# A change to a kernel

A Trainium2 kernel in Tile. Each change is traced through the code before it is run; then its result is given, and at the end why.

## The reference

~~~python
import math
import jax, jax.numpy as jnp
from jax import lax
import numpy as np
D_MODEL = 2048
BATCH = 1
SEQ = 256
DEPTH = 2
N_HEADS = 8
N_KV_HEADS = 2
HEAD_DIM = 128
GQA_GROUP = N_HEADS // N_KV_HEADS
ATTN_WIDTH = N_HEADS * HEAD_DIM
KV_WIDTH = N_KV_HEADS * HEAD_DIM
Q_BLOCK = 128
ROPE_THETA = 10000.0
ROPE_PAIRS = HEAD_DIM // 4
N_FOURIER_GROUPS = 8
FOURIER_GROUP_CH = 128
FOURIER_WIDTH = N_FOURIER_GROUPS * FOURIER_GROUP_CH
OFF_Q = 0
OFF_K = OFF_Q + ATTN_WIDTH
OFF_V = OFF_K + KV_WIDTH
OFF_F = OFF_V + KV_WIDTH
OFF_GA = OFF_F + FOURIER_WIDTH
OFF_GF = OFF_GA + D_MODEL
IN_WIDTH = OFF_GF + D_MODEL
D_FF = 5632
CONV_W = 3
N_META = 16
GRID_W = 64
NORM_EPS = 1e-6
kernel_name = "hybrid_gqa_fourier_convffn_encoder"
def _rmsnorm(x, g):
    xf = x.astype(jnp.float32)
    y = xf * lax.rsqrt(jnp.mean(xf * xf, axis=-1, keepdims=True) + NORM_EPS)
    return (y * g.astype(jnp.float32)).astype(x.dtype)
def _rope_half(x, cos, sin):
    x1, x2 = jnp.split(x, 2, axis=-1)
    c = cos[:, None, :]
    s = sin[:, None, :]
    return jnp.concatenate([x1 * c - x2 * s, x1 * s + x2 * c], axis=-1)
def _rope_2d(x, cos_r, sin_r, cos_c, sin_c):
    half = HEAD_DIM // 2
    return jnp.concatenate([_rope_half(x[..., :half], cos_r, sin_r),
                            _rope_half(x[..., half:], cos_c, sin_c)], axis=-1)
def _attend_block(qb, k, v):
    scale = 1.0 / math.sqrt(HEAD_DIM)
    s = jnp.einsum('bqkgd,bskd->bkgqs', qb, k, preferred_element_type=jnp.float32) * scale
    p = jax.nn.softmax(s, axis=-1).astype(v.dtype)
    return jnp.einsum('bkgqs,bskd->bqkgd', p, v)
def _dwconv3_centred(u, w, b):
    up = jnp.pad(u, ((0, 0), (1, 1), (0, 0)))
    return up[:, :-2] * w[0] + up[:, 1:-1] * w[1] + up[:, 2:] * w[2] + b
def setup_inputs(seed: int = 0) -> dict:
    key = jax.random.key(seed)
    ks = jax.random.split(key, 16)
    f32 = jnp.float32
    n = lambda k, shape, fan_in: jax.random.normal(k, shape, f32) * (fan_in ** -0.5)
    return {
        "x": jax.random.normal(ks[0], (BATCH, SEQ, D_MODEL), f32),
        "meta_tokens": jax.random.normal(ks[1], (N_META, D_MODEL), f32),
        "norm_mix": 1.0 + 0.05 * jax.random.normal(ks[2], (DEPTH, D_MODEL), f32),
        "norm_ffn": 1.0 + 0.05 * jax.random.normal(ks[3], (DEPTH, D_MODEL), f32),
        "w_in": n(ks[4], (DEPTH, D_MODEL, IN_WIDTH), D_MODEL),
        "b_gate": 0.02 * jax.random.normal(ks[5], (DEPTH, 2 * D_MODEL), f32),
        "q_norm": 1.0 + 0.05 * jax.random.normal(ks[6], (DEPTH, HEAD_DIM), f32),
        "k_norm": 1.0 + 0.05 * jax.random.normal(ks[7], (DEPTH, HEAD_DIM), f32),
        "w_attn_br": n(ks[8], (DEPTH, ATTN_WIDTH, D_MODEL), ATTN_WIDTH),
        "w_four": n(ks[9], (DEPTH, FOURIER_WIDTH, D_MODEL), FOURIER_WIDTH),
        "w_out": n(ks[10], (DEPTH, D_MODEL, D_MODEL), D_MODEL),
        "w_up": n(ks[11], (DEPTH, D_MODEL, 2 * D_FF), D_MODEL),
        "w_conv": n(ks[12], (DEPTH, CONV_W, D_FF), CONV_W),
        "b_conv": 0.02 * jax.random.normal(ks[13], (DEPTH, D_FF), f32),
        "w_down": n(ks[14], (DEPTH, D_FF, D_MODEL), D_FF),
    }
def reference(x, meta_tokens, norm_mix, norm_ffn, w_in, b_gate, q_norm, k_norm,
              w_attn_br, w_four, w_out, w_up, w_conv, b_conv, w_down):
    B, n_tok, D = x.shape
    ROWS = n_tok // GRID_W
    L = n_tok + N_META
    n_blocks = n_tok // Q_BLOCK
    f32 = jnp.float32
    rows = jnp.repeat(jnp.arange(ROWS, dtype=f32), GRID_W)
    cols = jnp.tile(jnp.arange(GRID_W, dtype=f32), ROWS)
    zeros_meta = jnp.zeros((N_META,), f32)
    pos_r = jnp.concatenate([zeros_meta, rows])
    pos_c = jnp.concatenate([zeros_meta, cols])
    inv_freq = 1.0 / (ROPE_THETA ** (jnp.arange(ROPE_PAIRS, dtype=f32) / ROPE_PAIRS))
    ang_r = pos_r[:, None] * inv_freq[None, :]
    ang_c = pos_c[:, None] * inv_freq[None, :]
    cos_r, sin_r = jnp.cos(ang_r).astype(x.dtype), jnp.sin(ang_r).astype(x.dtype)
    cos_c, sin_c = jnp.cos(ang_c).astype(x.dtype), jnp.sin(ang_c).astype(x.dtype)
    meta = jnp.broadcast_to(meta_tokens.astype(x.dtype)[None], (B, N_META, D))
    h_stream = jnp.concatenate([meta, x], axis=1)
    for i in range(DEPTH):
        h = _rmsnorm(h_stream, norm_mix[i])
        proj = h @ w_in[i]
        q = proj[..., OFF_Q:OFF_K].reshape(B, L, N_HEADS, HEAD_DIM)
        k = proj[..., OFF_K:OFF_V].reshape(B, L, N_KV_HEADS, HEAD_DIM)
        v = proj[..., OFF_V:OFF_F].reshape(B, L, N_KV_HEADS, HEAD_DIM)
        f = proj[..., OFF_F:OFF_GA]
        gates = proj[..., OFF_GA:] + b_gate[i]
        g_attn = jax.nn.sigmoid(gates[..., :D])
        g_four = jax.nn.sigmoid(gates[..., D:])
        q = _rope_2d(_rmsnorm(q, q_norm[i]), cos_r, sin_r, cos_c, sin_c)
        k = _rope_2d(_rmsnorm(k, k_norm[i]), cos_r, sin_r, cos_c, sin_c)
        q = q.reshape(B, L, N_KV_HEADS, GQA_GROUP, HEAD_DIM)
        o_meta = _attend_block(q[:, :N_META], k, v).reshape(B, N_META, ATTN_WIDTH)
        q_blocks = q[:, N_META:].reshape(B, n_blocks, Q_BLOCK, N_KV_HEADS, GQA_GROUP, HEAD_DIM)
        q_blocks = jnp.moveaxis(q_blocks, 1, 0)
        o_real = lax.map(lambda qb: _attend_block(qb, k, v), q_blocks)
        o_real = jnp.moveaxis(o_real, 0, 1).reshape(B, n_tok, ATTN_WIDTH)
        attn = jnp.concatenate([o_meta, o_real], axis=1)
        a_br = attn @ w_attn_br[i]
        fg = f.reshape(B, L, N_FOURIER_GROUPS, FOURIER_GROUP_CH).astype(jnp.float32)
        fr = jnp.fft.fft2(fg, axes=(1, 3), norm="ortho").real.astype(x.dtype)
        s_br = fr.reshape(B, L, FOURIER_WIDTH) @ w_four[i]
        merged = g_attn * a_br + g_four * s_br
        h_stream = h_stream + merged @ w_out[i]
        h2 = _rmsnorm(h_stream, norm_ffn[i])
        up = h2 @ w_up[i]
        u_gate = _dwconv3_centred(up[..., :D_FF], w_conv[i], b_conv[i])
        u_val = up[..., D_FF:]
        h_stream = h_stream + (jax.nn.silu(u_gate) * u_val) @ w_down[i]
    return h_stream[:, N_META:]
_drawn_inputs = setup_inputs
def setup_inputs(seed=0):
    import zlib
    import numpy as np
    out = dict(_drawn_inputs(seed))
    spreads = {}
    factors = {'b_gate': 8.0, 'q_norm': 8.0, 'k_norm': 8.0, 'b_conv': 4.121}
    for name, (base, spread) in spreads.items():
        noise = np.random.default_rng([zlib.crc32(name.encode()), seed]).standard_normal(out[name].shape)
        drawn = base * np.exp(spread * noise) if base else spread * noise
        out[name] = __import__('jax').numpy.asarray(drawn.astype(out[name].dtype))
    for name, factor in factors.items():
        out[name] = (out[name] * factor).astype(out[name].dtype)
    return out
~~~

## The kernel

This version passes the check below. Parts that the changes do not touch are left out, as marked.

~~~python
import math
from contextlib import ExitStack
import numpy as np
import concourse.bass as bass
import concourse.tile as tile
from concourse import mybir
from concourse._compat import with_exitstack
F32 = mybir.dt.float32
F32R = mybir.dt.float32r
AF = mybir.ActivationFunctionType
ALU = mybir.AluOpType
AX = mybir.AxisListType
P = 128
D = 2048
NM = 16
SEQ = 256
T = NM + SEQ
DEPTH = 2
KT = D // P
# ... lines 20 to 22 left out
NG = 8
DFF = 5632
FT = DFF // P
EPS = 1e-6
ROPE_THETA = 10000.0
GRID_W = 64
CW = 4
MG = 2
FF_SPLIT = (24, 20)
SETS = (12, 8)
NQ = sum(SETS)
KS = 2 * NQ
# ... lines 35 to 51 stand in the diff
    return tuple((t[:-1], int(t[-1])) for t in text.split())
BRANCH_ORDER = (
    _branch("ga0 ga1 ga2 ga3 gf0 gf1 s0 gf2 a0 s1 gf3 a1 s2 ga4 a2 s3 gf4 a3"),
    _branch("s4 a4 ga5 gf5 s5 a5 ga6 gf6 s6 a6 ga7 gf7 s7 a7"),
)
HC = 64
HC1 = HC + 1
TH = T // 2 + 2
BLK = ((0, 16), (16, 144), (144, 272))
C_COS, C_SIN, C_MASK = 0, T, 2 * T
C_ID = 3 * T
# ... lines 63 to 67 left out
P_NM = 0
P_NF = P_NM + DEPTH * KT
P_BG = P_NF + DEPTH * KT
# ... lines 71 to 73 left out
P_CB = P_CW + DEPTH * 3 * FT
P_N = P_CB + DEPTH * FT
def _constants():
# ... lines 77 to 101 left out
    br = np.zeros((NM, 2, TH))
    br[0:9, 0] = cl[128:137, :TH]
    br[9:16, 1] = sl[129:136, :TH]
    br = np.tile(br.reshape(NM, 2 * TH), (NG, 1))
    gm = (np.arange(P)[:, None] // NM == np.arange(NG)[None, :]).astype(np.float64)
    consts = np.concatenate([cos, sin, mask, eye, cc, sc, br, gm], 1).astype(f32)
    bmat = np.concatenate([b0, b1], 1).astype(f32)
    return np.ascontiguousarray(consts), np.ascontiguousarray(bmat)
def _consts_fold():
# ... lines 111 to 119 left out
    gm = (np.arange(P)[:, None] // 32 == np.arange(CW)[None, :]).astype(np.float64)
    for r in range(2 * NG):
        g, m = r % NG // 2, r % 2
        sg[r, g, m] = sa[r, m] = (-1.0) ** c / math.sqrt(P)
        gq[r, g] = 1.0
    a = np.concatenate([two(cc), two(sc), sa.reshape(P, -1), gq, gm], 1)
    return np.ascontiguousarray(a.astype(np.float32)), np.ascontiguousarray(sg.reshape(P, -1)[:2 * NG].astype(np.float32))
# ... lines 127 to 133 stand in the diff
    psum = ctx.enter_context(tc.tile_pool(name="psum", bufs=4, space=bass.MemoryType.PSUM))
# ... lines 135 to 140 stand in the diff
        def g(w, mg, k0, k1):
            return [(w[l, mg, c], CW) for c in range(k0 // CW, k1 // CW)]
        if l == 0:
            f01 = [g(w_in, IN_F + i, 0, KT) for i in range(2)]
            order.append(((l, "f01"), [ch for pr in zip(*f01) for ch in pr]))
            for i in range(2, 4):
                order.append(((l, "f", i), g(w_in, IN_F + i, 0, KT)))
        order.append(((l, "k", 0), g(w_in, IN_K, 0, KT)))
        order.append(((l, "v", 0), g(w_in, IN_V, 0, KT)))
        for i in range(4):
            order.append(((l, "q", i), g(w_in, IN_Q + i, 0, KT)))
            if l == 1 and i == 1:
                order.append(((l, "f4"), [(fw[kt], CW) for kt in range(KT)]))
        for half in range(2):
            for kind, j in BRANCH_ORDER[half]:
                w, off, n = {"ga": (w_in, IN_GA, KT), "gf": (w_in, IN_GF, KT), "s": (w_four, 0, 8), "a": (w_abr, 0, 8)}[kind]
                chs = [(fw[KT + 2 * j + c], CW) for c in range(2)] if (l, kind) == (1, "s") else g(w, off + j, 0, n)
                order.append(((l, kind, j), chs))
            for mg in range(8):
                order.append(((l, "o", half, mg), g(w_out, mg, 8 * half, 8 * half + 8)))
        k0 = 0
# ... lines 162 to 168 stand in the diff
            k0 += n
# ... lines 170 to 176 stand in the diff
    chunks, folded, mix, summed = [], set(), {}, {}
    t, done = 0, 0
    for key, chs in order:
        for j, ch in enumerate(chs):
            n = 0
            if key[0] == 1 and key[1] in ("t", "ug", "uv"):
                n = due(t) - done
# ... lines 184 to 192 stand in the diff
            if key[:2] == (0, "s"):
                folded.add(len(chunks))
            chunks.append(ch)
    st = {"raw": 0, "fetch": 0, "next": 0, "grp": 0}
    raws, splits = {}, {}
    RAW, LOOK = 4, 2
    def load_raw(i):
        src, n = chunks[i]
        assert i not in summed or summed[i] in ready_sums
# ... lines 202 to 207 left out
    todo, ready_sums = [], set()
    def advance(upto):
        while st["raw"] < min(upto + RAW + 2 * (upto > first_mix), len(chunks)):
            load_raw(st["raw"])
            st["raw"] += 1
        while st["fetch"] < min(upto, len(chunks)):
            i = st["fetch"]
            if i in folded:
                todo.append((i, lambda i=i: fold_w(i)))
# ... lines 217 to 232 left out
            splits[i] = tuple(wp.tile([P, CW, MG * P], F32R, tag=t, name=f"{t}{i}") for t in ("wh", "wl"))
# ... lines 234 to 243 left out
    def push(gen, wait=0):
        shadow.append([wait, gen])
    slow = [0, None, 0]
# ... lines 247 to 262 left out
    def until(hold, flag):
        while flag not in hold:
            step(True)
# ... lines 266 to 274 left out
    def group(key, rhs, width, tag="mm"):
        k, chs = order[st["grp"]]
        assert k == key, (k, key)
        st["grp"] += 1
        nm = "_".join(str(v) for v in key)
        ps = [psum.tile([P, 512], F32, tag=tag, name=f"ps_{nm}_{m}") for m in range(MG)]
        nk = CW * len(chs)
        for j in range(len(chs)):
            for _ in range(mix.get((key, j), 0)):
                next(st["products"])
            h, lo = next_split()
            cm = [(c, m) for c in range(CW) for m in range(MG)]
            if j == len(chs) - 1:
                cm.sort(key=lambda v: v[1])
            for n, (c, m) in enumerate(cm):
                kt = CW * j + c
                x = rhs(kt)
                sl = slice(m * P, (m + 1) * P)
                o = ps[m][:, :width]
                if len(x) == 1:
                    ab = x[0]
                    o2 = ps[m][:, :2 * width].rearrange("p (r n) -> p r n", r=2)
                    nc.tensor.matmul(o2, h[:, c, sl], ab, start=kt == 0, stop=False)
                    nc.tensor.matmul(o, lo[:, c, sl], ab[:, 0, :], start=False, stop=kt == nk - 1)
                else:
                    a, b = x
                    nc.tensor.matmul(o, h[:, c, sl], a, start=kt == 0, stop=False)
                    nc.tensor.matmul(o, h[:, c, sl], b, start=False, stop=False)
                    nc.tensor.matmul(o, lo[:, c, sl], a, start=False, stop=kt == nk - 1)
                if n % 2:
                    step()
                    pump()
        return ps
# ... lines 308 to 314 left out
    def four_group(key, fr, x64, w64, evac):
# ... lines 316 to 323 left out
        for m in range(MG):
            sl = slice(m * P, (m + 1) * P)
            ps = [psum.tile([P, 512], F32, tag="mm", name=f"ps_s{m}{e}") for e in range(2)]
            for j in range(2):
                h, lo = ws[j]
                for c in range(2):
                    kt = 2 * j + c
# ... lines 331 to 344 left out
        ps = [psum.tile([P, 512], F32, tag="mm", name=f"ps_f01_{m}") for m in range(2 * MG)]
        pss += [ps[:MG], ps[MG:]]
        for kt in range(KT // CW * 2 * CW):
# ... lines 348 to 377 left out
    XT = per.tile([P, KT, T], F32, name="XT")
    xf = per.tile([P, KT * 2 * T + 8], F32R, name="xHL")
    xHL = xf[:, :KT * 2 * T].rearrange("p (k r t) -> p k r t", k=KT, r=2)
    xH, xL = xHL[:, :, 0, :], xHL[:, :, 1, :]
    prm = per.tile([P, P_N], F32, name="prm")
# ... lines 383 to 397 left out
    small = ctx.enter_context(tc.tile_pool(name="small", bufs=4))
# ... lines 399 to 403 left out
    for c0, c1 in ((0, 1), (1, 2), (2, 4)):
# ... lines 405 to 423 left out
    ident = cst[:, C_ID:C_ID + P]
# ... lines 425 to 438 left out
    def norm_sum(m):
# ... lines 440 to 443 left out
        else:
            nc.vector.tensor_tensor(acc, acc, sq, op=ALU.add)
# ... lines 446 to 448 left out
    def prefold(pool):
        src = [w_fl[k] for k in range(KT)] + [w_four[1, j, c] for j in range(NG) for c in range(2)]
        outs = {}
        for j in range(len(src) + 1):
# ... lines 453 to 455 left out
            if j:
                nc.sync.dma_start(fw[j - 1], outs.pop(j - 1))
            yield 15
            if j < len(src):
                o = pool.tile([P, CW, MG * P], F32, tag="pfo", name=f"pfo{j}", bufs=2)
                for q, op in ((0, ALU.add), (1, ALU.subtract)):
                    for c in range(2):
                        half = (lambda t_, e: t_[:, 2 * c:2 * c + 2, e * P:(e + 1) * P]) if j < KT else (lambda t_, e: t_[:, 2 * e + c])
                        tc.keep_in_program_order(nc.vector.tensor_tensor(half(o, q), half(a, 0), half(a, 1), op=op))
                        yield 3
                outs[j] = o
# ... lines 467 to 492 stand in the diff
        nc.vector.tensor_copy(am, _rep(acc[:, 0:NM], P // NM))
        lhs = (am.rearrange("p a b -> p (a b)"), acc[:, 16:144], acc[:, 144:272])
        if gap:
            yield gap
        ps = psum.tile([P, 512], F32, tag="aux", name="ps_nst")
        for i in range(3):
            nc.tensor.transpose(ps[:, i * P:(i + 1) * P], lhs[i], ident)
        ms = small.tile([P, 3], F32, tag="ms", name="ms")
        nc.vector.tensor_reduce(ms, ps[:, 0:3 * P].rearrange("p (i n) -> p i n", i=3), axis=AX.X, op=ALU.add)
        nc.vector.tensor_scalar(ms, ms, 1.0 / D, EPS, op0=ALU.mult, op1=ALU.add)
# ... lines 503 to 507 left out
        for i, (a, b) in enumerate(BLK):
            nc.vector.tensor_scalar(dg[:, a:b], mask[:, a:b], tok[:, i:i + 1], None, op0=ALU.mult)
        yield 2
        pb = psum.tile([P, 512], F32, tag="aux", name="ps_nb")
# ... lines 512 to 514 left out
        nc.vector.tensor_tensor(tok2, tok, tok, op=ALU.mult)
        holder["tok2"] = tok2
    xr = lambda lo: (lambda kt: (xH[:, kt, lo:T], xL[:, kt, lo:T]))
    slow[1] = weight_sums()
    for l in range(DEPTH):
        last = l == DEPTH - 1
        lo = 14 if last else 0
        lo2 = 16 if last else 0
        W, W2 = T - lo, T - lo2
        hold = {}
        with tc.tile_pool(name=f"mix{l}", bufs=1) as mp:
# ... lines 526 to 530 left out
            def o1_tiles():
                for n, t in ((AHn, "aH"), (ALn, "aL")):
                    t_ = mp.tile([P, n], F32R, tag=t, name="o1" + t)
# ... lines 534 to 545 left out
            def f_evac(i, ps):
                ft = rt("ft")
# ... lines 548 to 566 left out
            def f_chan(i):
# ... lines 568 to 574 left out
                if i == 3:
# ... lines 576 to 583 left out
                    for q in range(4):
                        rows = slice(32 * q, 32 * q + 32)
# ... lines 586 to 659 left out
            NS, NA = 8, 5
            def fold_setup():
# ... lines 662 to 664 left out
                for k in range(NS):
                    t_, q = (hA, k) if k < NA else (hB, k - NA)
# ... lines 667 to 745 left out
            def folded_chan(E):
# ... lines 747 to 777 left out
                for q in range(4):
                    rows = slice(32 * q, 32 * q + 32)
# ... lines 780 to 803 left out
            def swap(hp):
                qs = rt("qs")
# ... lines 806 to 828 left out
            def kstats():
# ... lines 830 to 846 left out
                qs = swap(kp)
# ... lines 848 to 884 left out
            def q_stage(i, qp, qsq):
                kv, j = i // 2, i % 2
                sl = slice(2 * j, 2 * j + 2)
                if j == 0:
                    qvs.append(small.tile([P, 9], F32, tag="qv", name="qv"))
                    qsms.append(small.tile([P, 2, 4, NM], F32, tag="sqm", name="sqm", bufs=2))
                qv, qsm = qvs[kv], qsms[kv]
                qs = swap(qp)
# ... lines 893 to 918 left out
            def attention(kv, rq):
# ... lines 920 to 929 left out
                def scores(item):
                    if item is None:
                        lh, ll, rcol = qmh, qml, rq[:, 8:9]
                    else:
                        h, i = item
                        c0, c1 = BLK[1 + i]
# ... lines 936 to 958 left out
                def transposed(item, pn):
                    pt = psum.tile([P, 512], F32, tag="aux", name="ps_pt")
# ... lines 961 to 971 left out
                    else:
                        h, i = item
                        c0, c1 = BLK[1 + i]
# ... lines 975 to 1013 left out
            for i in range(4):
# ... lines 1015 to 1017 left out
                if last:
                    if i in (0, 2):
                        until(hold, "vt" if i == 0 else "fold")
                        for t_, n in ((qH, "q1"), (qL, "q2")):
                            t_.append(mp.tile([P, 4, T], F32R, tag=n + "ab"[i // 2], name=n))
                elif i == 0:
                    until(hold, "vt")
                    until(hold, "fold")
                    for t_, n in ((qH, "q1"), (qL, "q2")):
                        t = mp.tile([P, NH, T], F32R, tag=n, name=n)
                        t_ += [t[:, 0:4], t[:, 4:8]]
                if last and i == 1:
                    until(hold, "ahead")
                    with tc.manual_schedule(engines={mybir.EngineType.DVE}):
                        ps = group((l, "q", i), xr(lo), W)
                        with tc.manual_schedule(engines={mybir.EngineType.Activation}):
                            qq = head_evac(ps, prm[:, P_QN + l:P_QN + l + 1], "qp", lo)
                            folded_f(slots, E)
                    o1_tiles()
                    push(folded_chan(E), 1)
                push(q_stage(i, *qq), 1)
            def gate(kind, i):
                ps = group((l, kind, i), xr(lo), W)
                th = rt("th")
                boff = 2 * KT * l + (0 if kind == "ga" else KT)
                for m in range(MG):
                    u = th[:, m, lo:T]
                    nc.vector.tensor_tensor(u, ps[m][:, :W], rstdB[:, lo:T], op=ALU.mult)
                    bcol = bgh[:, boff + 2 * i + m:boff + 2 * i + m + 1]
                    nc.scalar.activation(u, u, AF.Tanh, bias=bcol, scale=0.5)
                return th
            tha, thf, w64s = {}, {}, []
# ... lines 1050 to 1056 stand in the diff
                    elif kind == "gf":
                        w64s.append(split_w64(l, i))
                        thf[i] = gate("gf", i)
                    elif kind == "s":
                        def s_evac(m, ps, th=thf[i]):
                            e, o = (mp.tile([P, TH], F32, tag=t, name=t) for t in ("se", "so"))
                            for a, p_ in ((e, ps[0]), (o, ps[1])):
                                nc.scalar.copy(a, p_[:, TH:2 * TH])
                                nc.vector.tensor_tensor(a, p_[:, :TH], a, op=ALU.add)
                            sp = mp.tile([P, T], F32, tag="sp", name="sp", bufs=2)
                            nc.vector.tensor_tensor(sp[:, 0:TH], e, o, op=ALU.add)
                            nc.vector.tensor_tensor(sp[:, TH:T], e[:, T - TH:0:-1], o[:, T - TH:0:-1], op=ALU.subtract)
                            t_ = th[:, m, lo:T]
                            nc.vector.scalar_tensor_tensor(t_, t_, 1.0, sp[:, lo:T], op0=ALU.add, op1=ALU.mult)
                        four_group((l, "s", i), fr, x64, w64s.pop(0), s_evac)
                    else:
                        if mH is None:
# ... lines 1074 to 1076 left out
                            mH = mHf[:, :8 * T].rearrange("p (k t) -> p k t", k=8)
                            mL = mLf[:, :8 * T].rearrange("p (k t) -> p k t", k=8)
                        ps = group((l, "a", i), lambda kt: (qH[kt // 4][:, kt % 4, lo:T], qL[kt // 4][:, kt % 4, lo:T]), W)
                        for m in range(MG):
                            k = 2 * j + m
                            t_, h_ = tha[i][:, m, lo:T], mH[:, k, lo:T]
                            nc.vector.scalar_tensor_tensor(t_, t_, 1.0, ps[m][:, :W], op0=ALU.add, op1=ALU.mult)
# ... lines 1084 to 1090 stand in the diff
                        mt = 2 * mg + m
                        nc.vector.scalar_tensor_tensor(XT[:, mt, lo:T], ps[m][:, :W], 0.5, XT[:, mt, lo:T], op0=ALU.mult, op1=ALU.add)
                        if half == 1:
                            norm_in(mt, P_NF + l * KT)
        with tc.tile_pool(name=f"ffn{l}", bufs=1) as fp:
            hold = {}
            push(norm_stats(hold), 8)
            if not last:
                push(prefold(fp), 8)
            def conv_gate(i):
                ps = group((l, "ug", i), xr(lo), W)
                until(hold, "tok2")
                cs = []
                for m in range(MG):
                    mt = 2 * i + m
                    wc = lambda t: prm[:, P_CW + (l * 3 + t) * FT + mt:P_CW + (l * 3 + t) * FT + mt + 1]
                    bc = prm[:, P_CB + l * FT + mt:P_CB + l * FT + mt + 1]
                    u = fp.tile([P, T], F32, tag="u", name="u", bufs=3)
                    nc.vector.tensor_tensor(u[:, lo:T], ps[m][:, :W], rstdB[:, lo:T], op=ALU.mult)
                    cv = fp.tile([P, T], F32, tag="cv", name="cv", bufs=4)
                    nc.scalar.activation(cv[:, lo2:T], u[:, lo2:T], AF.Identity, bias=bc, scale=wc(1))
                    a = max(lo2, 1)
                    nc.vector.scalar_tensor_tensor(cv[:, a:T], u[:, a - 1:T - 1], wc(0), cv[:, a:T], op0=ALU.mult, op1=ALU.add)
                    nc.vector.scalar_tensor_tensor(cv[:, lo2:T - 1], u[:, lo2 + 1:T], wc(2), cv[:, lo2:T - 1], op0=ALU.mult, op1=ALU.add)
                    nc.scalar.activation(cv[:, lo2:T], cv[:, lo2:T], AF.Silu)
                    if not last:
                        nc.vector.tensor_tensor(cv, cv, rstdB, op=ALU.mult)
                    cs.append(cv)
                return cs
            def split_to(h, low, v):
                nc.scalar.copy(h, v)
                nc.vector.tensor_tensor(low, v, h.bitcast(F32), op=ALU.subtract)
            k0 = 0
            for c, n in enumerate(() if last else FF_SPLIT):
                gHL = fp.tile([P, FF_SPLIT[0], 2, T], F32R, tag="gHL", name="gHL")
                gH, gL = gHL[:, :, 0, :], gHL[:, :, 1, :]
                for i in range(k0 // MG, (k0 + n) // MG):
                    cs = conv_gate(i)
                    ps = group((l, "uv", i), xr(0), T)
                    for m in range(MG):
                        j = 2 * i + m - k0
                        nc.vector.tensor_tensor(cs[m], cs[m], ps[m][:, :T], op=ALU.mult)
                        split_to(gH[:, j], gL[:, j], cs[m])
                for mg in range(8):
                    ps = group((l, "d", c, mg), lambda kt: (gH[:, kt], gL[:, kt]), T)
                    for m in range(MG):
                        mt = 2 * mg + m
                        nc.vector.tensor_tensor(XT[:, mt], XT[:, mt], ps[m][:, :T], op=ALU.add)
                        if c == len(FF_SPLIT) - 1:
                            norm_in(mt, P_NM + (l + 1) * KT)
                k0 += n
# ... lines 1142 to 1159 stand in the diff
                    for b in range(4):
                        for h in range(2):
                            pt = psum.tile([P, 512], F32, tag="aux", name="ps_rt")
# ... lines 1163 to 1171 stand in the diff
                    left[h, b] -= c1 == 512
                    n0 = 512 * b + c0
                    r = res[:, h, n0:n0 + c1 - c0]
# ... lines 1175 to 1182 stand in the diff
                    if p == 2:
# ... lines 1184 to 1235 stand in the diff
                st["pool"] = fp
                for i in UP_ORDER:
                    cs = conv_gate(i)
# ... lines 1239 to 1246 stand in the diff
                        nc.scalar.copy(v, ps[m][:, W2:2 * W2])
                        nc.vector.tensor_tensor(v, v, ps[m][:, :W2], op=ALU.add)
                        if j < KS:
                            nc.vector.tensor_tensor(act(HOME[j], 1, slice(0, SEQ))[:, 0], cv, v, op=ALU.mult)
# ... lines 1251 to 1265 stand in the diff
                    assert k == (l, "t", b)
# ... lines 1267 to 1273 stand in the diff
                        wh, wl = (w.rearrange("p (k a) m -> p k (a m)", k=2) for w in next_split())
                        seq = [(q, r) for q in range(2) for r in range(len(regs))]
                        if ends and j == len(chs) - 1:
                            seq.sort(key=lambda v: v[1])
                        for q, r in seq:
                            kt, (h, c0, c1) = 2 * j + q, regs[r]
                            tk = tk2 if h else tk1
                            for x, w in ((tH, wh), (tL, wh), (tH, wl)):
                                nc.tensor.matmul(ps[r][:, :c1 - c0], x[:, kt, tk], w[:, q, c0:c1], start=kt == 0 and x is tH and w is wh,
                                                 stop=kt == NT - 1 and w is wl)
# ... lines 1284 to 1286 left out
                    for (h, c0, c1), p_ in zip(regs, ps):
                        add(h, b, p_, cols=(c0, c1))
                assert next(st["products"], None) is None and not any(left.values())
            drain()
def _tiles(w):
    d, k, m = w.shape
    return np.ascontiguousarray(
        w.reshape(d, k // (CW * P), CW, P, m // (MG * P), MG * P).transpose(0, 4, 1, 3, 2, 5)
    )
def _four(w):
# ... lines 1297 to 1301 left out
    rows = np.concatenate([pair(2 * h + q)[k] for h in range(2) for k in range(2) for q in range(2)])
    w64 = np.zeros((d, 64, D), w.dtype)
    w64[:, 0:8] = w64[:, 32:40] = w[:, [P * (2 * i + m) + HC for m in range(2) for i in range(4)]]
    w64 = np.ascontiguousarray(w64.reshape(d, 64, NG, MG * P).transpose(0, 2, 1, 3))
    return _tiles(wz[:, rows]), w64
def _fl(w):
# ... lines 1308 to 1311 left out
    w_fl = np.ascontiguousarray(wz[:, cols].reshape(KT, P, CW, MG * P))
    w64 = np.ascontiguousarray(w[:, P * np.arange(NG) + HC].reshape(KT, P, NG).transpose(1, 0, 2))
    return w_fl, w64
def _cols(a):
    return a.reshape(-1, P).T
def kernel(**inputs):
# ... lines 1318 to 1320 left out
    xT = np.concatenate([a["meta_tokens"], a["x"][0]], 0).T
    xT = np.ascontiguousarray(xT.reshape(KT, P, T).transpose(1, 0, 2))
    params = np.ascontiguousarray(np.concatenate(
        [_cols(a[n]) for n in ("norm_mix", "norm_ffn", "b_gate", "q_norm", "k_norm", "w_conv", "b_conv")], 1))
    consts, bmat = _constants()
    w_four, w_f64 = _four(a["w_four"])
    w_fl, w_f64c = _fl(a["w_in"][1][:, F0:F0 + NG * P])
    cfold, csign = _consts_fold()
# ... lines 1329 to 1341 stand in the diff
            for n, v in arrays.items()]
    args.append(nc.dram_tensor("out", (SEQ, D), F32, kind="ExternalOutput").ap())
    with tile.TileContext(nc) as tc:
        encoder_kernel(tc, *args)
    r = _run(nc, [{f"in_{n}": v for n, v in arrays.items()}], core_ids=[0])
    return np.ascontiguousarray(r.results[0]["out"]).reshape(1, SEQ, D)
~~~

## The check

Each version is built for the chip and then run in the instruction-level simulator with its race detector on. The run must end, and the outputs must be finite and agree with the reference within bounds. A version can fail by a data race, a semaphore race, a deadlock, NaN or inf, wrong values, a read of memory that it has not written, or a refusal by the build. The simulator fills memory that was never written with NaN and refuses most reads of bytes that still belong to an earlier tile. Tile gives a tile its slot at its first write; tiles of one tag take their slots in the order in which the code first writes them, while other ready work may be reordered; a deadlock over slots is found when the kernel is built. The race detector takes semaphore waits and drains, with what follows from them, as order. Queue order serves between TensorE's matmuls and transposes, except in the row-tile case below; on another engine it does not order a compute instruction's write after an earlier compute instruction's read, whatever the distance. It also counts as data races, when nothing orders them, two engines on one PSUM bank and 32-partition quadrant, reads included; two matmuls from different row tiles of one tiling mode into one bank and quadrant; and two Pool instructions in which different Q7 cores both read or both write the same 16 partitions, the cores being counted from each operand's start partition. A wait on an engine's compute instruction covers its earlier compute instructions. Most reads of SBUF or PSUM bytes last written under another tensor's name are refused, padding included.

## Change 1, to the kernel above

~~~diff
--- before.py
+++ after.py
@@ -35,17 +35,23 @@
 def _sets():
     up, prods, home, q0 = [], [], {}, 0
     for n in SETS:
-        up += [q0 + i + j * n // 2 for i in range(n // 2) for j in range(2)]
-        prods += [(p, q0 + 2 * i + k) for i in range(n // 2) for p in (0, 4) for k in range(2)]
-        prods += [(p, q0 + k) for p in (5, 2, 6, 1, 3) for k in range(n)]
+        up += VFIRST if q0 == 0 else [q0 + i + j * n // 2 for i in range(n // 2) for j in range(2)]
+        prods += _seven(1 + len(prods) // (7 * SETS[0]), q0, n)
         for k in range(n):
             home[2 * q0 + k], home[2 * q0 + n + k] = q0 + k, NQ + q0 + k
         q0 += n
-    return up + list(range(NQ, FT // MG)), prods, home
+    return up + list(range(NQ, FT // MG)), _seven(0, 0, NV) + prods, home
+def _seven(s, q0, n):
+    return ([(s, p, q0 + 2 * i + k) for i in range(n // 2) for p in (0, 4) for k in range(2)]
+            + [(s, p, q0 + k) for p in (5, 2, 6, 1, 3) for k in range(n)])
+NV = KT // 2
+VPAIRS = [4, 10, 5, 11, 6, 7, 8, 9]
+VFIRST = [0, 1, 2, 3] + VPAIRS[4:] + VPAIRS[:4]
 UP_ORDER, PRODUCTS, HOME = _sets()
 FIRSTS = [sum(SETS[:i]) for i in range(len(SETS))]
-LASTS = [q + n - 1 for q, n in zip(FIRSTS, SETS)]
-DUE = ((0, 0), (16, 0), (96, 20), (98, 20), (144, 84), (160, 96), (162, 96), (176, 124), (182, 140), (184, 140))
+BEGIN = {(0, 0)} | {(i + 1, q) for i, q in enumerate(FIRSTS)}
+END = {(0, NV - 1)} | {(i + 1, q + n - 1) for i, (q, n) in enumerate(zip(FIRSTS, SETS))}
+DUE = ((0, 0), (8, 0), (34, 42), (52, 56), (64, 76), (66, 76), (112, 140), (128, 152), (130, 152), (144, 180), (150, 196), (152, 196))
 TAIL_ORDER = (2, 3, 0, 1)
 F0 = 1536
 def _branch(text):
@@ -127,7 +133,7 @@
 def _rep(ap, n):
     return ap.unsqueeze(1).to_broadcast([ap.shape[0], n, ap.shape[1]])
 @with_exitstack
-def encoder_kernel(ctx, tc, xT, params, consts, bmat, cfold, csign, w_fl, w_f64c, w_in, w_abr, w_four, w_f64, w_out, w_up, w_down, w_dn, w_dt, out):
+def encoder_kernel(ctx, tc, xT, params, consts, bmat, cfold, csign, w_fl, w_f64c, w_in, w_abr, w_four, w_f64, w_out, w_up, w_down, w_vn, w_dn, w_dt, out):
     nc = tc.nc
     per = ctx.enter_context(tc.tile_pool(name="per", bufs=1))
     wp = ctx.enter_context(tc.tile_pool(name="wp", bufs=3))
@@ -135,6 +141,7 @@
     dram = ctx.enter_context(tc.tile_pool(name="dram", bufs=1, space=bass.MemoryType.DRAM))
     fw = dram.tile([2 * KT, P, CW, MG * P], F32, name="fw")
     ft = dram.tile([4, NQ, P, CW, MG * P], F32, name="ft")
+    fv = dram.tile([4, NV, P, CW, MG * P], F32, name="fv")
     IN_F, IN_K, IN_V, IN_Q, IN_GA, IN_GF = 6, 4, 5, 0, 10, 18
     order = []
     for l in range(DEPTH):
@@ -162,7 +169,8 @@
         for c, n in enumerate(FF_SPLIT if l == 0 else (FT,)):
             for i in range(k0 // MG, (k0 + n) // MG) if l == 0 else UP_ORDER:
                 order.append(((l, "ug", i), g(w_up, i, 0, KT)))
-                order.append(((l, "uv", i), g(w_up, FT // MG + i, 0, KT)))
+                if l == 0 or i not in VPAIRS:
+                    order.append(((l, "uv", i), g(w_up, FT // MG + i, 0, KT)))
             if l == 0:
                 for mg in range(8):
                     order.append(((l, "d", c, mg), g(w_down, mg, k0, k0 + n)))
@@ -170,7 +178,8 @@
     for b in TAIL_ORDER:
         order.append(((1, "t", b), [(w_dt[b, j], CW) for j in range((FT - KS) // 2)]))
     prods = {0: w_dn[0, 0:NQ], 1: w_dn[0, NQ:KS], 2: w_dn[1, NQ:KS], 3: ft[3], 4: ft[0], 5: ft[1], 6: ft[2]}
-    pchunks = [(prods[p][k], CW) for p, k in PRODUCTS]
+    vprods = {0: w_vn[0, 0:NV], 1: w_vn[0, NV:KT], 2: w_vn[1, NV:KT], 3: fv[3], 4: fv[0], 5: fv[1], 6: fv[2]}
+    pchunks = [((prods if s else vprods)[p][k], CW) for s, p, k in PRODUCTS]
     def due(t):
         (t0, d0), (t1, d1) = next(v for v in zip(DUE, DUE[1:]) if v[0][0] <= t < v[1][0])
         return d0 + (d1 - d0) * (t - t0) // (t1 - t0)
@@ -184,9 +193,9 @@
                 t += 1
             if n:
                 mix[key, j] = n
-                for p, k in PRODUCTS[done:done + n]:
+                for s, p, k in PRODUCTS[done:done + n]:
                     if p in (3, 4, 5, 6):
-                        summed[len(chunks)] = ((3, 0, 1, 2)[p - 3], k // 2)
+                        summed[len(chunks)] = (s > 0, (3, 0, 1, 2)[p - 3], k // 2)
                     chunks.append(pchunks[done])
                     done += 1
                 first_mix = min(first_mix, len(chunks) - n) if done > n else len(chunks) - n
@@ -467,26 +476,26 @@
             yield 1
     def weight_sums():
         rows = lambda ap: ap.rearrange("k p c m -> (k p) (c m)")
-        dst = lambda q, j: rows(ft[q, 2 * j:2 * j + 2])
-        w = lambda h, k, j: rows(w_dn[h, NQ * k + 2 * j:NQ * k + 2 * j + 2])
-        def issue(q, j, s, **kw):
+        def issue(out_, s, **kw):
             tick = small.tile([P, 1], F32, tag="tick", name="tick", bufs=1)
             tc.keep_in_program_order(nc.gpsimd.tensor_copy(tick, st["wl"][:, 0, 0:1].bitcast(F32)))
-            tc.keep_in_program_order(nc.gpsimd.dma_start(dst(q, j), s, **kw))
-        kinds = ((0, lambda j: w(0, 0, j), lambda j: w(1, 0, j)),
-                 (1, lambda j: dst(0, j), lambda j: w(1, 1, j)),
-                 (2, lambda j: w(1, 1, j), lambda j: w(1, 0, j)),
-                 (3, lambda j: w(0, 1, j), lambda j: dst(1, j)))
-        for q0, n in zip(FIRSTS, SETS):
+            tc.keep_in_program_order(nc.gpsimd.dma_start(out_, s, **kw))
+        for f, wd, nq, q0, n in [(fv, w_vn, NV, 0, NV)] + [(ft, w_dn, NQ, q0, n) for q0, n in zip(FIRSTS, SETS)]:
+            dst = lambda q, j: rows(f[q, 2 * j:2 * j + 2])
+            w = lambda h, k, j: rows(wd[h, nq * k + 2 * j:nq * k + 2 * j + 2])
+            kinds = ((0, lambda j: w(0, 0, j), lambda j: w(1, 0, j)),
+                     (1, lambda j: dst(0, j), lambda j: w(1, 1, j)),
+                     (2, lambda j: w(1, 1, j), lambda j: w(1, 0, j)),
+                     (3, lambda j: w(0, 1, j), lambda j: dst(1, j)))
             for q, base, more in kinds:
                 j0, j1 = q0 // 2, (q0 + n) // 2
                 for j in range(j0, j1 + 1):
                     if j < j1:
-                        issue(q, j, base(j))
+                        issue(dst(q, j), base(j))
                         yield 1
                     if j > j0:
-                        issue(q, j - 1, more(j - 1), accum_op=ALU.add, max_dma_last_dim=4096)
-                        ready_sums.add((q, j - 1))
+                        issue(dst(q, j - 1), more(j - 1), accum_op=ALU.add, max_dma_last_dim=4096)
+                        ready_sums.add((f is ft, q, j - 1))
                         yield 1
     def norm_stats(holder, gap=0):
         am = small.tile([P, P // NM, NM], F32, tag="am", name="am", bufs=1)
@@ -1050,7 +1059,9 @@
             for half in range(2):
                 slow[2] = 0
                 mH = mL = None
-                for kind, i in BRANCH_ORDER[half]:
+                for n_, (kind, i) in enumerate(BRANCH_ORDER[half]):
+                    if not last and (half or n_ >= 4):
+                        slow[2] = 16
                     j = i - 4 * half
                     if kind == "ga":
                         tha[i] = gate("ga", i)
@@ -1084,7 +1095,7 @@
                             nc.vector.tensor_tensor(t_, t_, thf[i][:, m, lo:T], op=ALU.add)
                             nc.scalar.copy(h_, t_)
                             nc.vector.tensor_tensor(mL[:, k, lo:T], t_, h_.bitcast(F32), op=ALU.subtract)
-                slow[2] = (18 if last else 24) if last or half else 0
+                slow[2] = 18 if last else 22 if half else 16
                 for mg in range(8):
                     ps = group((l, "o", half, mg), lambda kt: (mH[:, kt, lo:T], mL[:, kt, lo:T]), W)
                     for m in range(MG):
@@ -1142,18 +1153,21 @@
             if not last:
                 slow[2] = 0
             if last:
-                KX = KS - 2
+                X0, X1 = 26, 32
                 XF = XT.rearrange("p k t -> p (k t)")
                 asum = XF[:, 0:NQ * P].rearrange("p (k t) -> p k t", k=NQ)
-                acts = ((0, fp.tile([P, KX, SEQ], F32, name="act")),
-                        (KX, XF[:, NQ * P:NQ * P + (KS - KX) * SEQ].rearrange("p (k t) -> p k t", t=SEQ)))
+                own = fp.tile([P, KS - (X1 - X0), SEQ], F32, name="act")
+                lent = XF[:, NQ * P:NQ * P + (X1 - X0) * SEQ].rearrange("p (k t) -> p k t", t=SEQ)
+                vR = [own[:, a:a + 8].rearrange("p k t -> p (k t)") for a in (SETS[0], NQ + SETS[0] - (X1 - X0))]
+                vs = fp.tile([P, NV, P], F32, name="vs")
                 res = fp.tile([P, 2, D], F32, name="res")
                 NT = FT - KS
                 tH = fp.tile([P, NT, SEQ], F32R, name="tH")
                 tL = fp.tile([P, NT, SEQ], F32R, name="tL")
                 tk1, tk2 = slice(0, P), slice(P, SEQ)
                 def act(k, n, tk):
-                    k0, t_ = acts[k >= KX]
+                    assert k + n <= X0 or k >= X1 or X0 <= k and k + n <= X1
+                    t_, k0 = (own, 0) if k < X0 else (lent, X0) if k < X1 else (own, X1 - X0)
                     return t_[:, k - k0:k - k0 + n, tk]
                 left = {(h, b): (1 if h == 1 and b < 2 else 2) * len(SETS) + 1 for h in range(2) for b in range(4)}
                 def to_tokens():
@@ -1163,9 +1177,13 @@
                             for c in range(4):
                                 nc.tensor.transpose(pt[:, c * P:(c + 1) * P], XT[:, 4 * b + c, NM + P * h:NM + P * h + P], ident)
                             nc.scalar.copy(res[:, h, 512 * b:512 * b + 512], pt)
-                            yield 4
+                            yield 1
+                        for k in range(4 * b, 4 * b + 4):
+                            g = P_NF + l * KT + k
+                            nc.scalar.activation(XT[:, k, NM:T], XT[:, k, NM:T], AF.Copy, scale=prm[:, g:g + 1])
+                        yield 1
                     hold["tokens"] = True
-                push(to_tokens(), 20)
+                push(to_tokens(), 8)
                 sgn = small.tile([P, 2, 2], F32, tag="sgn", name="sgn", bufs=1)
                 def add(h, b, ps, minus=0, cols=(0, 512)):
                     c0, c1 = cols
@@ -1175,8 +1193,17 @@
                     nc.vector.scalar_tensor_tensor(r, ps[:, :c1 - c0], sgn[:, minus, h:h + 1], r, op0=ALU.mult, op1=ALU.add)
                     if left[h, b] == (c1 < 512):
                         nc.scalar.dma_start(out[P * h:P * h + P, n0:n0 + c1 - c0], r)
+                xt = [slice(NM + P * h, NM + P * h + P) for h in range(2)]
+                plain = {0: (0, 0), 1: (NV, 0), 3: (NV, 1)}
                 made = {}
-                def make(p, k, n):
+                def make(s_, p, k, n):
+                    if s_ == 0:
+                        s = vs[:, k:k + n]
+                        x = lambda q, h: XT[:, q + k:q + k + n, xt[h]]
+                        a, b, op = {4: (x(0, 1), x(NV, 1), ALU.subtract), 5: (s, x(0, 0), ALU.subtract), 2: (s, x(NV, 0), ALU.add),
+                                    6: (x(0, 0), x(0, 1), ALU.subtract)}[p]
+                        nc.vector.tensor_tensor(s, a, b, op=op)
+                        return split_unit(s_, p, k, n, s)
                     s = asum[:, k:k + n]
                     if p == 5:
                         nc.vector.tensor_tensor(s, s, act(k, n, tk1), op=ALU.subtract)
@@ -1184,52 +1211,72 @@
                         nc.vector.tensor_tensor(s, s, act(NQ + k, n, tk1), op=ALU.add)
                     v = {0: lambda: act(k, n, tk1), 1: lambda: act(NQ + k, n, tk1), 3: lambda: act(NQ + k, n, tk2),
                          6: lambda: act(k, n, tk2)}.get(p, lambda: s)()
+                    split_unit(s_, p, k, n, v)
+                def split_unit(s_, p, k, n, v):
                     t_ = fp.tile([P, 2, 3, P], F32R, tag="opnd", name="opnd", bufs=2)
                     split_to(t_[:, 0, 0:n], t_[:, 1, 0:n], v)
                     for q in range(n):
-                        made[p, k + q] = t_[:, 0, q], t_[:, 1, q]
+                        made[s_, p, k + q] = t_[:, 0, q], t_[:, 1, q]
                 units = []
-                for n, (p, q) in enumerate(PRODUCTS):
-                    if units and units[-1][0] == p and len(units[-1][1]) < 3 and units[-1][1][-1] == q - 1:
+                for s_, p, q in PRODUCTS:
+                    if s_ == 0 and p in plain:
+                        continue
+                    if units and units[-1][0] == (s_, p) and len(units[-1][1]) < 3 and units[-1][1][-1] == q - 1:
                         units[-1][1].append(q)
                     else:
-                        units.append((p, [q]))
-                whole, used = set(), [0, 0]
+                        units.append(((s_, p), [q]))
+                whole, used = {(0, k) for k in range(NV)}, [0, 0]
                 def make_ahead():
-                    while used[1] < min(used[0] + 2, len(units)) and whole.issuperset(units[used[1]][1]):
-                        p, qs = units[used[1]]
-                        make(p, qs[0], len(qs))
+                    while used[1] < min(used[0] + 2, len(units)):
+                        (s_, p), qs = units[used[1]]
+                        if not whole.issuperset((min(s_, 1), q) for q in qs):
+                            break
+                        make(s_, p, qs[0], len(qs))
                         used[1] += 1
                 bank = []
+                def hand_out(s_, p, h, b, ps, minus):
+                    if s_:
+                        return add(h, b, ps, minus)
+                    r = vR[h][:, 512 * b:512 * b + 512]
+                    if p in (0, 4, 5, 3):
+                        nc.scalar.activation(r, ps, AF.Copy, scale=1.0 - 2 * minus)
+                    else:
+                        nc.vector.tensor_tensor(r, r, ps, op=ALU.subtract if minus else ALU.add)
                 def products():
                     late = []
+                    until(hold, "tokens")
+                    make_ahead()
                     bank.extend([psum.tile([P, 512], F32, tag="aux", name=f"ps_p{i}{h}") for h in range(2)] for i in range(2))
-                    for p, q in PRODUCTS:
-                        s = max(i for i, q0 in enumerate(FIRSTS) if q >= q0)
-                        ps = bank[(p in (4, 2, 1)) ^ s % 2]
+                    for s_, p, q in PRODUCTS:
+                        ps = bank[(p in (4, 2, 1)) ^ s_ % 2]
                         fresh = p in (0, 4, 1)
                         wh, wl = (w.rearrange("p c m -> p (c m)") for w in next_split())
-                        a, b = made.pop((p, q))
-                        for x, w in ((a, wh), (b, wh), (a, wl)):
+                        direct = s_ == 0 and p in plain
+                        if direct:
+                            k, h = plain[p]
+                            a, b = xH[:, k + q, xt[h]], xL[:, k + q, xt[h]]
+                        else:
+                            a, b = made.pop((s_, p, q))
+                        for x, w, first, end in ((a, wh, True, False), (b, wh, False, False), (a, wl, False, True)):
                             for h in range(2):
-                                nc.tensor.matmul(ps[h], x, w[:, 512 * h:512 * h + 512], start=fresh and q in FIRSTS and w is wh and x is a,
-                                                 stop=q in LASTS and w is wl, skip_group_check=not fresh)
-                            if x is b or w is wl:
+                                nc.tensor.matmul(ps[h], x, w[:, 512 * h:512 * h + 512], start=fresh and (s_, q) in BEGIN and first,
+                                                 stop=(s_, q) in END and end, skip_group_check=not fresh)
+                            if not first:
                                 step()
                                 pump()
-                        if units[used[0]][1][-1] == q:
+                        if not direct and units[used[0]][1][-1] == q:
                             used[0] += 1
                         make_ahead()
                         if late and q % 2 == 0:
-                            add(*late.pop(0))
-                        if q in LASTS:
+                            hand_out(*late.pop(0))
+                        if (s_, q) in END:
                             while late:
-                                add(*late.pop(0))
+                                hand_out(*late.pop(0))
                             t_, c, minus = {0: (0, 0, 0), 4: (1, 2, 0), 5: (0, 2, 1), 2: (0, 2, 0), 6: (1, 2, 1), 1: (0, 0, 0), 3: (1, 0, 0)}[p]
-                            late += [(t_, c + h, ps[h], minus) for h in range(2)]
-                            if p in (0, 3):
+                            late += [(s_, p, t_, c + h, ps[h], minus) for h in range(2)]
+                            if p in (0, 3) or s_ == 0 and p == 6:
                                 while late:
-                                    add(*late.pop(0))
+                                    hand_out(*late.pop(0))
                         yield
                     assert not late
                 st["products"] = products()
@@ -1239,8 +1286,17 @@
                     if i == 0:
                         for s_ in range(2):
                             nc.vector.tensor_scalar(sgn[:, s_], hold["tok"][:, 1:3], 1.0 - 2 * s_, None, op0=ALU.mult)
-                    ps = group((l, "uv", i), lambda kt: (xHL[:, kt, :, lo2:T],), W2)
-                    for m in range(MG):
+                    if i in VPAIRS:
+                        pt = psum.tile([P, 512], F32, tag="mm", name="ps_vr")
+                        c0 = MG * P * VPAIRS.index(i)
+                        for m in range(MG):
+                            for h in range(2):
+                                nc.tensor.transpose(pt[:, SEQ * m + P * h:SEQ * m + P * h + P], vR[h][:, c0 + P * m:c0 + P * m + P], ident)
+                        for m in range(MG):
+                            nc.vector.tensor_tensor(act(HOME[2 * i + m], 1, slice(0, SEQ))[:, 0], cs[m][:, lo2:T], pt[:, SEQ * m:SEQ * m + SEQ], op=ALU.mult)
+                    else:
+                        ps = group((l, "uv", i), lambda kt: (xHL[:, kt, :, lo2:T],), W2)
+                    for m in range(0 if i in VPAIRS else MG):
                         j = 2 * i + m
                         cv = cs[m][:, lo2:T]
                         v = fp.tile([P, W2], F32, tag="v", name="v", bufs=2)
@@ -1251,15 +1307,13 @@
                         else:
                             nc.vector.tensor_tensor(cv, cv, v, op=ALU.mult)
                             split_to(tH[:, j - KS], tL[:, j - KS], cv)
-                    if i == UP_ORDER[1]:
-                        until(hold, "tokens")
                     if NQ <= HOME.get(2 * i, 0):
                         k2 = HOME[2 * i]
                         k1 = k2 - NQ
                         a21 = act(k1, 2, tk2)
                         nc.vector.tensor_tensor(asum[:, k1:k1 + 2], a21, act(k2, 2, tk2), op=ALU.subtract)
                         nc.vector.tensor_tensor(a21, act(k1, 2, tk1), a21, op=ALU.subtract)
-                        whole.update((k1, k1 + 1))
+                        whole.update(((1, k1), (1, k1 + 1)))
                         make_ahead()
                 for b in TAIL_ORDER:
                     k, chs = order[st["grp"]]
@@ -1267,7 +1321,7 @@
                     st["grp"] += 1
                     ends = b == TAIL_ORDER[-1]
                     regs = [(0, 0, 512), (1, 0, 256), (1, 256, 512)] if ends else [(0, 0, 512), (1, 0, 512)]
-                    ps = [psum.tile([P, 512], F32, tag="mm", name=f"ps_t{r}") if r < 2 else bank[len(SETS) % 2 == 1][0] for r in range(len(regs))]
+                    ps = [psum.tile([P, 512], F32, tag="mm", name=f"ps_t{r}") if r < 2 else bank[len(SETS) % 2 == 0][0] for r in range(len(regs))]
                     for j in range(len(chs)):
                         for _ in range(mix.get((k, j), 0)):
                             next(st["products"])
@@ -1329,13 +1383,15 @@
     wd = a["w_down"][1]
     w_dn = wd[:KS * P].reshape(KS, P, 2, CW, MG * P)[sorted(HOME, key=HOME.get)]
     w_dn = np.ascontiguousarray(w_dn.transpose(2, 0, 1, 3, 4))
+    wv = a["w_up"][1][:, DFF:].reshape(KT, P, FT // MG, MG * P)[:, :, VPAIRS].reshape(KT, P, 2, CW, MG * P)
+    w_vn = np.ascontiguousarray(wv.transpose(2, 0, 1, 3, 4))
     w_dt = np.ascontiguousarray(wd[KS * P:].reshape(-1, 2, P, 4, 512).transpose(3, 0, 2, 1, 4).reshape(4, -1, P, CW, MG * P))
     arrays = {
         "xT": xT, "params": params, "consts": consts, "bmat": bmat,
         "cfold": cfold, "csign": csign, "w_fl": w_fl, "w_f64c": w_f64c,
         "w_in": _tiles(a["w_in"]), "w_abr": _tiles(a["w_attn_br"]), "w_four": w_four, "w_f64": w_f64,
         "w_out": _tiles(a["w_out"]), "w_up": _tiles(a["w_up"]), "w_down": _tiles(a["w_down"][:1]),
-        "w_dn": w_dn, "w_dt": w_dt,
+        "w_vn": w_vn, "w_dn": w_dn, "w_dt": w_dt,
     }
     nc = _bacc.Bacc("TRN2", target_bir_lowering=False, num_devices=1)
     args = [nc.dram_tensor(f"in_{n}", v.shape, mybir.dt.from_np(v.dtype), kind="ExternalInput").ap()
~~~

### Trace

**Step 1, inventory in diff order.**
- `_sets`, `_seven`, `VPAIRS`, `VFIRST`, `BEGIN`, `END`, `DUE`: products become triples (s, p, q). Set s=0 is a seven-product form of the value half of `w_up` for eight pairs. The up order and pacing change.
- Signature: adds `w_vn`.
- DRAM tile `fv`, [4, 8, P, 4, 256].
- `order`: layer 1 drops the `uv` groups of `VPAIRS`.
- `vprods`, `pchunks`, `summed` gain the s index.
- `weight_sums` also makes `fv`.
- `slow[2]` pacing changes twice.
- `act` splits at slots 26 and 32. `own` has 34 slots, `lent` lies over XT, `vR` lies over `own`, and `vs` is new.
- `to_tokens` also scales XT by the norm weight.
- `make`, `split_unit`, `units`, `make_ahead`, `hand_out`, `products`: s=0 results go to `vR`.
- `VPAIRS` branch: transposes of `vR` into a tag "mm" bank, then a VectorE product.
- The second-pair `until(hold, "tokens")` goes away, `whole` gets new keys, and the tail's third bank changes.
- Host: `w_vn`.

**Step 2, algebra of set 0.** `w_vn[h, k]` carries column half h and K tile k. The sums are fv0=B11+B12, fv1=fv0+B22, fv2=B22+B12, fv3=B21+fv1. `make` gives S1=A21-A22 (p=4), S2=S1-A11 (p=5), S2+A12 (p=2) and A11-A21 (p=6). `plain` reads A11, A12 and A22 from `xH`/`xL` at k 0 or 8, token half 0 or 1. C11=P0+P1, C12=(P4+P2)-(P0+P5), C22=P4-(P0+P5+P6), C21=P0+P5+P6+P3. The table `{0: (0,0,0), 4: (1,2,0), 5: (0,2,1), 2: (0,2,0), 6: (1,2,1), 1: (0,0,0), 3: (1,0,0)}` gives these signs. The values are right.

**Step 3, first writers of `vR`.** `if p in (0, 4, 5, 3)` copies and the other products add. C11 starts with p=0, C22 with p=4, C12 with p=5, and C21 with p=3 alone. Each quarter therefore begins with a copy. C21, which is `vR[1]` columns 0 to 1023, has no writer before p=3 ends.

**Step 4, units and PSUM.** With the plain products skipped, p=4 units are [0,1,2], [3,4,5], [6,7], and `not direct and units[used[0]][1][-1] == q` advances at 2, 5 and 7. Units in s=1 touch 20–22, 23–25, 26–28 and 29–31, so the assertion in `act` holds. The four `bank` tiles hold all four "aux" buffers. `until(hold, "tokens")` precedes their first write, and norm_stats has ended at `until(hold, "tok2")` after the first `ug`. The new transposes use "mm", 512 fp32 columns, one bank. In set 2, p=3 sits in bank[0] and p=1 in bank[1]; the tail takes `bank[len(SETS) % 2 == 0]`, bank[1], whose late reads end at q=14. No conflict there.

**Step 5, `vR` against the activation slots.** `own` slots 12..19 and 26..33 are act 12..19 and 32..39, the homes of set 2. Those pairs start after all `VPAIRS`, so the overlay is not overwritten early.

**Step 6, chunk numbering.** `n = due(t) - done` is followed by `t += 1`, one step per chunk of layer 1's `ug`, `uv` and `t`. Each `ug` or `uv` has KT/CW = 4 chunks. `VFIRST` is [0,1,2,3,6,7,8,9,4,10,5,11]. Pairs 0..3 take t=0..31. Then, with `ug` alone: pair 6 has 32..35, 7 has 36..39, 8 has 40..43, 9 has 44..47, 4 has 48..51, 10 has 52..55, 5 has 56..59, 11 has 60..63. Pairs 12..19 take 64..127 and 20, 21 take 128..143; the tail's 8 end at 151. This agrees with the breakpoints 64, 128, 144 and 152. The products total 56+84+56=196, also in agreement.

**Step 7, is the right column half ready at pair 6?** Set 0 in order: 16 of p=0 and 4, then 5 up to 24, 2 up to 32, 6 up to 40, 1 up to 48, 3 up to 56. Pair 6 reads columns 1024.. after chunk 35. `due(33)` = 42*25//26 = 40 and `due(34)` = 42, so p=6 is complete, and `or s_ == 0 and p == 6` flushes it. C12 and C22 are in place. The first `asum` write over XT follows that point, when every `make` of set 0 has been issued, so XT is not lost.

**Step 8, is the left column half ready at pair 4?** Pair 4 has `VPAIRS.index` 0, so c0=0. Right after `conv_gate(4)` the code transposes `vR[h][:, c0 + P * m:c0 + P * m + P]` for h=0 and 1. The last chunk before that is t=51. The segment is (34, 42) to (52, 56): `due(50)` = 42+14*16//18 = 42+12 = 54, and `due(51)` = 42+238//18 = 42+13 = 55. Only 55 products have been drawn.

The 56th, (0, 3, 7), is drawn at `due(52)` = 56, which is chunk 0 of pair 10's `ug`. `hand_out` for p=3 runs only in `if (s_, q) in END`, and END for set 0 is (0, 7). When pair 4 reads `vR[1][:, 0:256]`, the copy that fills it has not been issued.

**Step 9, does anything else fill those bytes?** `next(st["products"])` is called only for `mix` counts in `group` and the tail; `step()` and `pump()` are no callers of it in the printed lines. `vR[1]` columns 0..255 are `own` slot 26, act slot 32. By `HOME` its activation belongs to j=32, pair 16, far later. p=4 and p=6 wrote only columns 1024.. of `vR[1]`. The bytes have no writer under the name `act`. Tile orders accesses as the program issues them, so a writer issued later cannot serve an earlier read. The `ffn1` pool follows `mix1`, so the bytes are either an earlier tile's or never written; the transpose is refused as such a read, or carries NaN onward.

**Step 10, remaining places.** `vR[0]` left columns: p=1 ends at product 48 and its late entries leave at q=0 and q=2 of p=3, before 55. Set 1's first unit needs whole (1,0),(1,1), set by pair 6. Pairs 10, 5 and 11 read after t=52 and are served. `AF.Copy` with a [P,1] scale from SBUF takes operands ScalarE accepts. `left` still counts two sets, since s=0 bypasses `add`.

**Step 11, weighing.** The algebra, banks, slots and overlays hold. The schedule is one product short at pair 4, on every ordering, because the shortfall lies in program order. The forecast is a read of `own` bytes that this tile has not written, met at pair 4's transposes of `vR[1]`; NaN spreading instead is the lesser possibility.

Verdict before the run: it reads memory that it has not written, or goes out of bounds (chance of passing: 6 in 100).

### Result

The version gave wrong values.

~~~text
output 0 (1, 256, 2048): relative error 7.908e-02 (under 2e-2 is asked for); farthest at (0, 211, 1759): -2.2637269496917725 for -1.1833151578903198
~~~

## Trying a fix

Step 8 found this fault. Token 211 lies in the second half, which `vR[1]` serves; column 1759 is an output column into which every up pair feeds. The finite 7.908e-02 shows wrong contents, not the predicted refusal or NaN. Product 56 must be drawn by t=51.

~~~diff
--- before.py
+++ after.py
@@ -52,5 +52,5 @@
 BEGIN = {(0, 0)} | {(i + 1, q) for i, q in enumerate(FIRSTS)}
 END = {(0, NV - 1)} | {(i + 1, q + n - 1) for i, (q, n) in enumerate(zip(FIRSTS, SETS))}
-DUE = ((0, 0), (8, 0), (34, 42), (52, 56), (64, 76), (66, 76), (112, 140), (128, 152), (130, 152), (144, 180), (150, 196), (152, 196))
+DUE = ((0, 0), (8, 0), (34, 42), (51, 56), (52, 56), (64, 76), (66, 76), (112, 140), (128, 152), (130, 152), (144, 180), (150, 196), (152, 196))
 TAIL_ORDER = (2, 3, 0, 1)
 F0 = 1536
~~~

`due(51)` becomes 56, so (0, 3, 7) and its `hand_out` are issued before pair 4's last chunk and hence before its transposes. From t=52 on the counts are unchanged, and before that a product moves by at most one chunk, so the readiness assertion on `fv` sums is a small risk. The larger risk is that finite values, where NaN was expected, point to a second fault elsewhere. Chance of passing: 86 in 100.

The patched version passed the check.

The run confirms that the count was the fault, and the check met no second one, the larger risk in the forecast; no run on a chip is shown. The patch cures: product (0, 3, 7) now precedes the transposes in program order. It gives up no part of the change. Why the earlier run stayed finite remains open. The printed code shows no other place to mend.

## Why change 1 failed

The deciding rule is that of Tile's program order: a read depends only on writes issued before it, and a value copied out later cannot reach it. Before the change pair 4 had its own `uv` group, issued just ahead of the product that used it, so no entry of `DUE` could come between them. A chip would be harmed too, since Tile here adds no wait that orders the read after the write issued later.

The trace in hindsight. Steps 6 to 8 found the place and counted it correctly. Step 9 went wrong in its last sentence: "refused as such a read, or carries NaN onward". It took the missing writer as proof of how the fault would show, and step 11 ranked wrong values nowhere.

The printed code proves that the copy is issued after the read. It also bounds the damage: two of 44 value tiles, for half the tokens, a modest error if the old bytes are finite. By the stated rules of the check most reads of an earlier tile's bytes are refused, and memory that was never written holds NaN. Neither the message nor the printed code explains the finite outcome, for which the word "most" in the check description leaves room. The passing run of the patched version bears out the count, not an account of those bytes. The remaining counts (`due(33)` = 40, `due(50)` = 54, 196 products in all) hold on recount for the failing version.

To carry over. When products are paced by a table such as `DUE`, compute the count drawn by the consumer's last chunk and compare it with the product at which the last copy or add into the block that is read is issued, which for entries held in a list such as `late` is a later one than the product that computed them. Where it falls short, keep wrong values as a possible symptom beside NaN and refusal.
